# A change to a kernel

A Trainium2 kernel in raw Bass. Each change is traced through the code before it is run; then its result is given, and at the end why.

## The inputs

From the reference program:

~~~python
D_MODEL = 1024
BATCH = 1
SEQ = 256
DEPTH = 2
HEAD_DIM = 64
Q_BLOCK = 128
ROPE_THETA = 10000.0
NORM_EPS = 1e-6
NEG_INF = -1e30
MACARON_WEIGHT = 0.5
FFN_DIM = 2816
MEM_LEN = 256
XA_HEADS = 4
XA_HEAD_DIM = D_MODEL // XA_HEADS
MLA_HEADS = 4
MLA_Q_LORA = 192
MLA_KV_LORA = 128
MLA_NOPE_DIM = 64
MLA_ROPE_DIM = 32
MLA_V_DIM = 64
NSA_HEADS = 4
NSA_CMP_LEN = 32
NSA_CMP_STRIDE = 16
NSA_CMP_HIDDEN = 256
NSA_SEL_LEN = 64
NSA_SEL_BLOCKS = 8
NSA_SEL_Q_BLOCK = 64
NSA_WINDOW = 256
NSA_FORCE_SCORE = 1e4
FOX_HEADS = 4
S5_WIDTH = 256
S5_GROUP = 16
S5_GROUPS = S5_WIDTH // S5_GROUP
S5_STATE = 64
S5_DT_MIN = 1e-3
S5_DT_MAX = 1e-1
N_MIXERS = 4
GROUP_WIDTH = 256
MIX_WIDTH = N_MIXERS * GROUP_WIDTH
MLA_IN = MLA_Q_LORA + MLA_KV_LORA + MLA_ROPE_DIM
NSA_IN = NSA_HEADS * HEAD_DIM + 6 * HEAD_DIM + 3 * NSA_HEADS
FOX_IN = 3 * FOX_HEADS * HEAD_DIM + FOX_HEADS
S5_IN = S5_WIDTH
IN_WIDTH = MLA_IN + NSA_IN + FOX_IN + S5_IN
~~~

The reference program's inputs, by name, type and shape:

~~~text
x: float32 [1, 256, 1024]
mem: float32 [1, 256, 1024]
ffn1_pre_g: float32 [2, 1024]
ffn1_w_gate: float32 [2, 1024, 2816]
ffn1_w_up: float32 [2, 1024, 2816]
ffn1_w_down: float32 [2, 2816, 1024]
ffn1_post_g: float32 [2, 1024]
mix_pre_g: float32 [2, 1024]
mix_w_in: float32 [2, 1024, 2032]
mla_q_norm_g: float32 [2, 192]
mla_w_uq: float32 [2, 192, 384]
mla_kv_norm_g: float32 [2, 128]
mla_w_ukv: float32 [2, 128, 512]
nsa_cmp_pos: float32 [2, 2, 32, 64]
nsa_phi_w1: float32 [2, 2, 2048, 256]
nsa_phi_b1: float32 [2, 2, 256]
nsa_phi_w2: float32 [2, 2, 256, 64]
nsa_gate_b: float32 [2, 12]
fox_f_b: float32 [2, 4]
s5_lambda_re: float32 [2, 16, 64]
s5_lambda_im: float32 [2, 16, 64]
s5_log_dt: float32 [2, 16]
s5_b_re: float32 [2, 16, 64, 16]
s5_b_im: float32 [2, 16, 64, 16]
s5_c_re: float32 [2, 16, 16, 64]
s5_c_im: float32 [2, 16, 16, 64]
s5_d: float32 [2, 16, 16]
s5_glu_w: float32 [2, 256, 256]
s5_glu_b: float32 [2, 256]
mix_group_g: float32 [2, 4, 256]
mix_w_out: float32 [2, 1024, 1024]
mix_post_g: float32 [2, 1024]
xa_pre_g: float32 [2, 1024]
xa_mem_g: float32 [2, 1024]
xa_w_q: float32 [2, 1024, 1024]
xa_w_kv: float32 [2, 1024, 2048]
xa_w_o: float32 [2, 1024, 1024]
xa_post_g: float32 [2, 1024]
ffn2_pre_g: float32 [2, 1024]
ffn2_w_gate: float32 [2, 1024, 2816]
ffn2_w_up: float32 [2, 1024, 2816]
ffn2_w_down: float32 [2, 2816, 1024]
ffn2_post_g: float32 [2, 1024]
~~~

## The kernel

This version passes the check below. Parts that the changes do not touch are left out, as marked.

~~~python
from contextlib import ExitStack
import numpy as np
import concourse.bass as bass
from concourse import mybir
F32 = mybir.dt.float32
F32R = mybir.dt.float32r
ALU = mybir.AluOpType
ACT = mybir.ActivationFunctionType
AX = mybir.AxisListType
DEPTH, S, D, F = 2, 256, 1024, 2816
P = 128
TT = S // P
KT = D // P
UC = 256
UNIT = KT * UC
FU = F // UC
H, HD = 4, 64
MLA_D, MLA_R, MLA_Q, MLA_KV = 96, 32, 192, 128
QK_T = 96
# ... lines 20 to 27 left out
EPS = 1e-6
# ... lines 29 to 37 left out
M_PHI = N_IN
M_K = M_PHI + 4
M_V = M_K + 4
M_OUT = M_V + 4
M_Q = M_OUT + 4
M_O = M_Q + 4
N_MID = M_O + 4
# ... lines 45 to 53 stand in the diff
    global _at
    _at += n
    return _at - n
C_FFN1, C_MIX, C_XA, C_MEM, C_FFN2, C_GRP = (_cols(KT) for _ in range(6))
C_GLUB, C_PHIB, C_QN, C_KVN = _cols(2), _cols(4), _cols(2), _cols(1)
# ... lines 59 to 69 left out
K_MJ, K_MQ, K_HALF = _cols(CH + 1), _cols(NCH), _cols(3)
# ... lines 71 to 86 left out
    for cc, ss, dim in ((K_NCC, K_NSS, HD), (K_MCC, K_MSS, MLA_R)):
# ... lines 88 to 97 left out
def program(nc, x, memory, weights, cols, mats, post, consts, out, mem_scratch):
    ctx = ExitStack()
    with ctx:
# ... lines 101 to 103 left out
        w_hi = [sb(f"w_hi{s}", UNIT, F32R) for s in range(SLOTS)]
        w_lo = [sb(f"w_lo{s}", UNIT, F32R) for s in range(SLOTS)]
# ... lines 106 to 111 left out
        gain = sb("gain", D)
# ... lines 113 to 115 left out
        proj = sb("proj", TT * I_FV)
        mix_out = sb("mix_out", TT * 3 * 256)
# ... lines 118 to 128 left out
        PS = ctx.enter_context(nc.psum_tensor("PS", [P, 8 * 512], F32))
        def bank(b, n=1):
            return PS[:, b * 512:(b + n) * 512]
# ... lines 132 to 136 left out
        mask = con[:, K_MASK:K_MASK + P]
        h3 = v3(h[:, :], "p (t d) -> p t d", t=TT)
# ... lines 139 to 144 stand in the diff
        k_tok = v3(mix_out[:, TT * 384:TT * 768], "p (t h d) -> p t h d", t=TT, h=H)
        vm = v3(v_mla[:, :], "p (t h d) -> p t h d", t=TT, h=H)
# ... lines 147 to 178 left out
        y_ps = v3(PS[:, 0:4 * 512], "p (t d) -> p t d", t=TT)
# ... lines 180 to 194 left out
            assert _t[0] <= 160
            return st[:, _t[0] - n:_t[0]]
# ... lines 197 to 202 stand in the diff
        mx, nb, rc, cumt = (stat(8) for _ in range(4))
        s5_r = stat(TT)
# ... lines 205 to 208 left out
        sem, growth = {}, {}
        def signal(name, per_layer):
            sem[name], growth[name] = ctx.enter_context(nc.semaphore(name)), per_layer
            return name
# ... lines 213 to 226 stand in the diff
                s5_t0_act=1, s5_t0_dve=1, s5_v=1, s5_x=1, s5_y=1, s5_yc=1, s5_ga=1, s5_th=1, s5_g=1,
# ... lines 228 to 236 left out
                grp_xn=1, grp_t=3, xkv_done=8, xq_done=4, xs=4, xmax=4, xexp=4, xp=4, xt=4, xtc=4, xo=4, xoc=4,
        ).items():
# ... lines 239 to 245 stand in the diff
        s_mem = ctx.enter_context(nc.semaphore("mem_rows_in"))
# ... lines 247 to 251 left out
        class Engine:
            def __init__(self, eng, name, l):
                self.e, self.name, self.l, self.k = eng, name, l, 0
            def at(self, name, n):
                return sem[name], self.l * growth[name] + n + (name in CREDIT)
            def step(self, ins):
                ins.then_inc(own[self.name], 1)
                self.k += 1
                self.e.wait_ge(own[self.name], self.l * own_steps[self.name] + self.k)
                if self.name == "pool":
                    self.e.sem_inc(pool_held)
# ... lines 263 to 279 stand in the diff
            return (qn if g in (1, 2) else qa)[0:HALO[g], hh]
# ... lines 281 to 294 left out
        def _(sp):
            sp.dma_start(con[:, :], consts).then_inc(s_con, 16)
            sp.dma_start(work[:, :].rearrange("p (t d) -> p t d", t=TT),
                         memory.rearrange("(t p) d -> p t d", p=P)).then_inc(s_mem, 16)
            sp.dma_start(h3, x.rearrange("(t p) d -> p t d", p=P)).then_inc(x_in, 16)
            sp.dma_start(pcol[:, :], cols[0]).then_inc(s_first, 16)
            sp.dma_start(pmat[:, :], mats[0]).then_inc(s_first, 16)
            with sp.Fori(0, DEPTH) as l:
                E = Engine(sp, "sp", l)
                def load(s, unit):
# ... lines 305 to 324 stand in the diff
                    if m - SLOTS in PHI_M:
                        sp.wait_ge(*E.at(unit_done[s], n))
                    else:
                        sp.wait_ge(*E.at(split_done[s], ns))
                    load(s, 3 * FU + m)
                ffn_loads(1)
        @block.gpsimd
        def _(pool):
            g = nc.gpsimd
            for name in sorted(CREDIT):
                pool.sem_inc(sem[name], 1)
# ... lines 336 to 339 left out
            half = con[:, K_HALF:K_HALF + 1]
            minus1 = con[:, K_HALF + 1:K_HALF + 2]
            pool.wait_ge(b_var, 1)
# ... lines 343 to 350 stand in the diff
                    E.step(g.tensor_tensor(o, a, b, op))
                def ts(o, a, s1, op0, s2=None, op1=ALU.bypass):
                    E.step(g.tensor_scalar(o, a, s1, s2, op0, op1))
                def reduce_angle(a, k, t):
                    ts(k, a, 0.15915494309189535, ALU.mult)
                    ts(k, k, 12582912.0, ALU.add)
                    ts(k, k, 12582912.0, ALU.subtract)
# ... lines 358 to 364 stand in the diff
                tt(lrdt, LR, dt_, ALU.mult)
# ... lines 366 to 379 left out
                pool.sem_inc(pool_held)
# ... lines 381 to 416 left out
                g.tensor_tensor(s_c[1], s_c[1], tc5, ALU.add).then_inc(sem["s5_c_done"], 1)
# ... lines 418 to 435 left out
                for q, src in enumerate((brw, biw)):
                    ts(v3(zone[:, q * 1024:(q + 1) * 1024], "p (g j c) -> p g j c", g=PAIRS, j=CH), src, 1.0, ALU.mult)
                ts(v3(rope_t[:, 0:NCH], "p (g q) -> p g q", g=1), v3(q01, "p (g q) -> p g q", g=1), 1.0, ALU.mult)
                tt(s_mag, bc(r4, 2, NCH), bc(rope_t[:, 0:NCH], 1, PAIRS), ALU.mult)
# ... lines 440 to 448 stand in the diff
                pool.tensor_copy(vn[:, 1, :, 0:HD], pr3[:, :, I_VW:I_VW + HD]).then_inc(sem["nsa_v"], 1)
# ... lines 450 to 461 stand in the diff
            a = nc.scalar
            act.wait_ge(s_mem, 16)
            for t in range(TT):
                i = a.activation(zone[:, t * D:(t + 1) * D], w3[:, t], ACT.Square, accum_out=ss[0][:, t:t + 1])
            i.then_inc(b_ss, 1)
            act.wait_ge(b_t, 1)
            a.activation(zone[:, 0:2048], PS[:, 4 * 512:8 * 512], ACT.Copy).then_inc(b_tc, 1)
# ... lines 469 to 473 left out
            with act.Fori(0, DEPTH) as l:
                E = Engine(act, "act", l)
                def split(s, n, ns, w=UC):
                    act.wait_ge(*E.at(unit_done[s], n))
                    act.wait_ge(*E.at(raw_in[s], n * 16 + 16))
                    o, i = (v3(x_[:, :], "p (k n) -> p k n", n=UC)[:, :, 0:w] for x_ in (w_hi[s], raw[s]))
                    a.activation(o, i, ACT.Copy).then_inc(sem[hi_done[s]], 1)
# ... lines 481 to 491 stand in the diff
                        if k % 2 == 0:
# ... lines 493 to 528 stand in the diff
                with act.Fori(1, FU // 2) as i:
# ... lines 530 to 538 left out
                a.activation(zone[:, 3072:3584], proj[:, 40:552], ACT.Sin, scale=-1.0, bias=quarter)
                a.activation(zone[:, 3584:4096], nsa_q[:, 40:552], ACT.Sin).then_inc(sem["trig_done"], 1)
                with act.Fori(FU // 2, FU - 1) as i:
                    ffn_piece(0, i, False)
# ... lines 543 to 550 stand in the diff
                    s, n, _ = mid(m)
                    act.wait_ge(*E.at(unit_done[s], n + 1))
# ... lines 553 to 564 left out
                s, n, _ = mid(0)
                act.wait_ge(*E.at(unit_done[s], n + 1))
                act.wait_ge(*E.at("s5_w_done", 1))
# ... lines 568 to 579 left out
                for q, (lo, w) in enumerate(((I_CQ, MLA_Q), (I_CKV, MLA_KV))):
                    for t in range(TT):
# ... lines 582 to 588 stand in the diff
                                 ACT.Copy).then_inc(sem["s5_lb_act"], 1)
# ... lines 590 to 598 left out
                for k in range(2):
                    a.activation(cq_t[0:QK_T, k], bank(6)[0:QK_T, k * S:(k + 1) * S], ACT.Copy,
                                 scale=pcol[0:QK_T, C_QN + k:C_QN + k + 1])
                a.activation(ckv_t, bank(7)[:, 0:S], ACT.Copy, scale=pcol[:, C_KVN:C_KVN + 1]).then_inc(sem["mla_t1c"], 1)
# ... lines 603 to 609 left out
                a.activation(vm[:, :, :, 0:HD], kvp[:, :, :, HD:2 * HD], ACT.Copy).then_inc(sem["mla_nope"], 1)
# ... lines 611 to 616 left out
                a.activation(s_tmp[0], bank(4), ACT.Copy).then_inc(sem["s5_yc"], 1)
                act.wait_ge(*E.at("mla_t2", 1))
                a.activation(qk_a[0:MLA_D, 0:H * S], bank(2, 2)[0:MLA_D], ACT.Copy).then_inc(sem["mla_qt"], 1)
                act.wait_ge(*E.at("s5_ga", 1))
                a.activation(s_tmp[2], s_tmp[1], ACT.Tanh, scale=GELU_S).then_inc(sem["s5_th"], 1)
# ... lines 622 to 632 left out
                for i_ in range(2):
                    i = a.activation(s_tmp[1][:, i_ * S:(i_ + 1) * S], bank(5)[:, i_ * S:(i_ + 1) * S], ACT.Tanh,
                                     scale=0.5, bias=half_b[:, i_:i_ + 1])
# ... lines 636 to 638 left out
                a.activation(kc2[0:HD, :], bank(6)[0:HD], ACT.Copy).then_inc(sem["nsa_tc_act"], 1)
# ... lines 640 to 642 left out
                a.activation(gates, gates, ACT.Tanh, scale=0.5).then_inc(sem["gate_th"], 1)
# ... lines 644 to 647 left out
                def attention(g):
# ... lines 649 to 652 left out
                    for hh in range(H):
                        i = a.activation(probs[:, 1024 + hh * P:1024 + (hh + 1) * P], s0[:, hh], ACT.Exp,
                                         scale=SCALE[g], bias=nb[:, 4 + hh:5 + hh])
                    i.then_inc(sem["att_exp"], 1)
                def attention_t(g):
                    act.wait_ge(*E.at("att_t", g + 1))
                    a.activation(probs_t[:, 0:512], bank(5), ACT.Copy).then_inc(sem["att_tc_act"], 1)
                attention(0)
                s, n, _ = mid(8)
                act.wait_ge(*E.at(unit_done[s], n + 1))
                act.wait_ge(*E.at("mem_in", 16))
                for k in range(KT):
                    a.activation(xh3[:, k], zone[:, 2048 + k * S:2048 + (k + 1) * S], ACT.Copy,
                                     scale=pcol[:, C_MEM + k:C_MEM + k + 1]).then_inc(sem["x_hi_done"], 1)
# ... lines 667 to 670 left out
                a.activation(v3(hx2, "p (a n) -> p a n", n=NC_CMP), v3(hx2, "p (a n) -> p a n", n=NC_CMP),
                                 ACT.Tanh, scale=GELU_S).then_inc(sem["phi_th"], 1)
                def evac_kv(m):
                    s, n, _ = mid(m)
                    q = m - M_K
                    act.wait_ge(*E.at(unit_done[s], n + 1))
                    if q == 4:
                        act.wait_ge(*E.at("x_split", FILL[FI_MEM] + KT))
# ... lines 679 to 688 left out
                a.activation(vct[0:NC_CMP], bank(5)[0:NC_CMP, 64:128], ACT.Copy, scale=0.5).then_inc(sem["phi_c"], 1)
                act.wait_ge(*E.at("fox_cum", 1))
                a.activation(ncum, bank(6)[:, 0:S], ACT.Copy,
                                 scale=-1.0 / SCALE[3]).then_inc(sem["fox_nc"], 1)
                act.wait_ge(*E.at("fox_tq", 1))
                a.activation(qk_a[0:HD, 0:H * S], bank(6, 2)[0:HD], ACT.Copy).then_inc(sem["fox_qt"], 1)
# ... lines 695 to 704 left out
                a.activation(probs_t[0:NC_CMP, 0:1024], bank(6, 2)[0:NC_CMP], ACT.Copy).then_inc(sem["cmp_tc"], 1)
# ... lines 706 to 720 left out
                for t in range(TT):
                    for q in range(3):
# ... lines 723 to 729 stand in the diff
                for k in (6, 7):
                    a.activation(xh3[:, k], s_out[:, k - 6], ACT.Copy).then_inc(sem["x_hi_done"], 1)
                for k in range(6):
                    if k % 2 == 0:
                        act.wait_ge(*E.at("grp_t", k // 2 + 1))
                    a.activation(xh3[:, k], rows_of_t[:, k], ACT.Copy, scale=pcol[:, C_GRP + k:C_GRP + k + 1]).then_inc(sem["x_hi_done"], 1)
# ... lines 736 to 743 stand in the diff
                    act.wait_ge(*E.at("xmax", q + 1))
                    for t in range(TT):
                        i = a.activation(probs[:, (q % 2) * 512 + t * S:(q % 2) * 512 + (t + 1) * S],
                                         bank(6 + q % 2)[:, t * S:(t + 1) * S], ACT.Exp, scale=256 ** -0.5,
                                         bias=nb[:, 2 * q + t:2 * q + t + 1],
                                         accum_out=rc[:, 2 * q + t:2 * q + t + 1])
                    i.then_inc(sem["xexp"], 1)
                def xa_out(q):
                    act.wait_ge(*E.at("xo", q + 1))
                    a.activation(work[:, q * 512:(q + 1) * 512], bank(q % 2), ACT.Copy).then_inc(sem["xoc"], 1)
                for q in range(4):
                    m = M_Q + q
# ... lines 756 to 762 stand in the diff
                xa_out(2)
                xa_out(3)
                for q in range(4):
                    act.wait_ge(*E.at("xoc", q + 1))
                    if q == 0:
                        s, n, _ = mid(28)
                        act.wait_ge(*E.at(unit_done[s], n + 1))
# ... lines 770 to 780 stand in the diff
                act.dma_start(pcol[:, :], cols[l + 1]).then_inc(sem["pcol_in"], 16)
                act.dma_start(pmat[:, :], mats[l + 1]).then_inc(sem["pmat_in"], 16)
                ffn_piece(1, 0, False)
                with act.Fori(1, FU - 1) as i:
                    ffn_piece(1, i, False)
# ... lines 786 to 795 stand in the diff
        @block.vector
        def _(dve):
            v = nc.vector
            dve.wait_ge(b_ss, 1)
            v.tensor_scalar(ss[0], ss[0], 1.0 / D, EPS, ALU.mult, ALU.add).then_inc(b_var, 1)
            dve.wait_ge(b_rstd, 1)
            for t in range(TT):
                v.tensor_scalar(w3[:, t], w3[:, t], rstd[0][:, t:t + 1], None, ALU.mult).then_inc(b_xn, 1)
            with dve.Fori(0, DEPTH) as l:
# ... lines 805 to 807 left out
                def stt(o, x_, s_, y_, op0, op1):
                    return v.scalar_tensor_tensor(out=o, in0=x_, scalar=s_, in1=y_, op0=op0, op1=op1)
                def split(s, ns, w=UC):
                    dve.wait_ge(*E.at(hi_done[s], ns + 1))
                    o, i, j = (v3(x_, "p (k n) -> p k n", n=UC)[:, :, 0:w] for x_ in (w_lo[s][:, :], raw[s][:, :], w_f[s]))
                    tt(o, i, j, ALU.subtract).then_inc(sem[split_done[s]], 1)
                def split_mid(m):
# ... lines 815 to 829 stand in the diff
                    for k in range(KT):
                        if k % 2 == 0:
                            dve.wait_ge(*E.at("x_hi_done", FILL[fi] + k + 2))
                        stt(xl3[:, k], rows_of_t[:, k], pcol[:, gc + k:gc + k + 1], x_f[:, k],
# ... lines 834 to 883 stand in the diff
                split_mid(2)
# ... lines 885 to 889 left out
                        i = v.tensor_copy(u_to[32 * j:32 * j + 32, q], u_ps[32 * q:32 * q + 32, :, :, CH - 1 - j])
# ... lines 891 to 898 stand in the diff
                i.then_inc(sem["mla_xn"], 1)
# ... lines 900 to 902 left out
                tt(k_ps[:, :, 0:C2], k_ps[:, :, 0:C2], v3(pmat[:, W_D:W_D + PAIRS * C2], "p (g c) -> p g c",
                                                                g=PAIRS), ALU.add).then_inc(sem["s5_kd"], 1)
# ... lines 905 to 928 left out
                tt(s_x[1][:, :, 1:NCH + 1], tgq[0], tgq[2], ALU.add).then_inc(sem["s5_x"], 1)
# ... lines 930 to 944 left out
                tt(k_tok[:, :, :, HD + R2:], bc(r2[:, :, 0, 0:R2], 2, H), bc(r1[:, :, 0, R2:], 2, H), ALU.add).then_inc(sem["mla_tok"], 1)
# ... lines 946 to 1043 left out
                            x_f[:, k], ALU.mult, ALU.subtract).then_inc(sem["x_split"], 1)
                dve.wait_ge(*E.at("s5_ss", 1))
                v.tensor_scalar(s5_r, bank(0)[:, S:S + TT], 1.0 / 256, EPS, ALU.mult, ALU.add).then_inc(sem["s5_var"], 1)
# ... lines 1047 to 1059 left out
                s, n, _ = mid(M_PHI + 3)
                dve.wait_ge(*E.at(unit_done[s], n + 1))
# ... lines 1062 to 1068 left out
                stt(hx, hx2, 1.0, hx, ALU.add, ALU.mult).then_inc(sem["phi_hid"], 1)
# ... lines 1070 to 1106 left out
                attention_out(2)
                split_mid(23)
# ... lines 1109 to 1116 stand in the diff
                    if n_ % 2 == 0:
                        dve.wait_ge(*E.at("x_hi_done", FILL[FI_MO] + n_ + 2))
                    if k >= 6:
                        i = tt(xl3[:, k], s_out[:, k - 6], x_f[:, k], ALU.subtract)
# ... lines 1121 to 1123 left out
                    i.then_inc(sem["x_split"], 1)
# ... lines 1125 to 1148 left out
                for q in range(4):
                    dve.wait_ge(*E.at("x_hi_done", FILL[FI_XO] + q + 1))
                    tt(x_lo[:, q * 512:(q + 1) * 512], work[:, q * 512:(q + 1) * 512],
# ... lines 1152 to 1160 stand in the diff
                ffn_piece(1, 0, False)
                with dve.Fori(1, FU - 1) as i:
# ... lines 1163 to 1170 left out
        def _(pe):
# ... lines 1172 to 1179 left out
            pe.wait_ge(b_one, 1)
            with pe.Fori(0, DEPTH) as l:
# ... lines 1182 to 1202 stand in the diff
                    if fill is not None:
                        pe.wait_ge(*E.at("x_split", FILL[fill] + KT))
                    for t in range(TT):
                        i = three([((xh3[:, k, t * P:(t + 1) * P], xl3[:, k, t * P:(t + 1) * P]),
                                    (w_hi[s][:, k * UC:k * UC + w], w_lo[s][:, k * UC:k * UC + w]))
                                   for k in range(KT)], o[:, t * UC:t * UC + w])
# ... lines 1209 to 1216 stand in the diff
                                      for w in (w_hi, w_lo))
                            for q in range(2):
                                mm(o[q], ah, wh[q], first and j == 0, False)
# ... lines 1220 to 1225 stand in the diff
                        pe.wait_ge(s_con, 16)
                        pe.wait_ge(*E.at("xn_ready", 2 * p + t + 1))
                        for k in range(KT):
                            i = t_.transpose(rows_of_t[:, k, t * P:(t + 1) * P], w3[:, t, k * P:(k + 1) * P], ident)
                            if t == TT - 1 and k % 2 == 1:
# ... lines 1231 to 1245 stand in the diff
                    ffn_down(f, 0, True, False)
                    with pe.Fori(2, FU) as i:
# ... lines 1248 to 1252 left out
                pe.wait_ge(*E.at("h_done", 0))
# ... lines 1254 to 1256 left out
                def token_unit(m, fill=None):
                    s, n, ns = mid(m)
# ... lines 1259 to 1261 left out
                s, n, ns = mid(0)
# ... lines 1263 to 1265 left out
                pe.wait_ge(*E.at("s5_w_done", 1))
                pe.wait_ge(s_con, 16)
                pe.wait_ge(*E.at("x_split", FILL[FI_MIX] + KT))
# ... lines 1269 to 1372 left out
                def phi_unit(m):
                    s, n, _ = mid(m)
# ... lines 1375 to 1406 left out
                def kv_unit(m):
                    s, n, ns = mid(m)
# ... lines 1409 to 1499 left out
                for q in range(4):
                    s, n, ns = mid(M_OUT + q)
                    pe.wait_ge(*E.at("x_split", FILL[FI_MO] + 2 * q + 2))
                    unit_rows(s, ns, [(xh3[:, k], xl3[:, k]) for k in MO_ORDER[2 * q:2 * q + 2]], q == 0, q == 3)
                pe.wait_ge(*E.at("x_split", FILL[FI_MO] + KT))
                rows_transposed(2)
                def xa_scores(q):
                    pe.wait_ge(*E.at("xq_done", q + 1))
# ... lines 1508 to 1521 left out
                def xa_values(q):
# ... lines 1523 to 1525 left out
                    for d in range(2):
                        for m_ in range(TT):
                            i = mm(bank(q % 2)[:, d * S:(d + 1) * S], xv[:, m_, q * UC + d * P:q * UC + (d + 1) * P],
                                   probs_t[:, (q % 2) * 512 + m_ * S:(q % 2) * 512 + (m_ + 1) * S], m_ == 0, m_ == 1)
# ... lines 1530 to 1536 stand in the diff
                    if q >= 2:
# ... lines 1538 to 1542 left out
                for q in range(4):
                    s, n, ns = mid(M_O + q)
                    pe.wait_ge(*E.at("x_split", FILL[FI_XO] + q + 1))
# ... lines 1546 to 1549 left out
def pack(inputs):
# ... lines 1551 to 1559 left out
        at = l * N_UNITS
# ... lines 1561 to 1595 left out
    for l in range(DEPTH):
        c, m = cols[l], mats[l]
        for base, name in ((C_FFN1, "ffn1_pre_g"), (C_MIX, "mix_pre_g"), (C_XA, "xa_pre_g"),
                           (C_MEM, "xa_mem_g"), (C_FFN2, "ffn2_pre_g"), (C_GRP, "mix_group_g")):
# ... lines 1600 to 1615 left out
        for q in range(G5):
            pair, e = q // 2, q % 2
            rows, at = slice(e * ST5, (e + 1) * ST5), pair * C2 + e * C5
# ... lines 1619 to 1640 left out
~~~

## The check

Each version is built for the chip and then run in the instruction-level simulator with its race detector on. The run must end, and the outputs must be finite and agree with the reference within bounds. A version can fail by a data race, a semaphore race, a deadlock, NaN or inf, wrong values, a read of memory that it has not written, or a refusal by the build. The simulator fills memory that was never written with NaN and refuses most reads of bytes that still belong to an earlier tile.

## Change 1, to the kernel above

~~~diff
--- before.py
+++ after.py
@@ -45,9 +45,14 @@
 SLOTS = 3
 assert N_MID % SLOTS == 0
 MID_N = N_MID // SLOTS
-SLOT_USES = 2 * FU + MID_N
 PHI_M = list(range(M_PHI, M_PHI + 4))
-SPLITS = [SLOT_USES - sum(m % SLOTS == s for m in PHI_M) for s in range(SLOTS)]
+FFN_SLOTS = ((0, 1, 2, 0), (1, 2, 0, 1))
+def mid_slot(m):
+    return (m + 1) % SLOTS
+def ffn_uses(f, s):
+    return sum(n * (s == q) for n, q in zip((FU, FU, FU - 1, 1), FFN_SLOTS[f]))
+SLOT_USES = [ffn_uses(0, s) + MID_N + ffn_uses(1, s) for s in range(SLOTS)]
+SPLITS = [SLOT_USES[s] - sum(mid_slot(m) == s for m in PHI_M) for s in range(SLOTS)]
 N_UNITS = 2 * 3 * FU + N_MID
 _at = 0
 def _cols(n):
@@ -139,6 +144,7 @@
         w3 = v3(work[:, :], "p (t d) -> p t d", t=TT)
         xh3 = v3(x_hi[:, :], "p (k s) -> p k s", k=KT)
         xl3 = v3(x_lo[:, :], "p (k s) -> p k s", k=KT)
+        y_sq_rows = [mix_out[:, 0:D], proj[:, 0:D]]
         pr3 = v3(proj[:, :], "p (t n) -> p t n", t=TT)
         mo = v3(mix_out[:, :], "p (t m h d) -> p t m h d", t=TT, m=3, h=H)
         q_tok = v3(mix_out[:, 0:TT * 384], "p (t h d) -> p t h d", t=TT, h=H)
@@ -197,6 +203,7 @@
         NORMS = 10
         N_PF1, N_QF1, N_PM, N_MLA, N_GRP, N_QM, N_PX, N_QX, N_PF2, N_QF2 = range(NORMS)
         norm_w = [2] * NORMS
+        RSTD = (0, 2, 4, 6, 7, 8, 10, 12, 14, 16)
         norm_w[N_MLA], norm_w[N_GRP] = 4, 6
         ss = [stat(w) for w in norm_w]
         rstd = [stat(w) for w in norm_w]
@@ -213,14 +220,14 @@
         def bc(ap, dim, n):
             a = ap.unsqueeze(dim)
             return a.to_broadcast([n if i == dim else d for i, d in enumerate(a.shape)])
-        raw_in = [signal(f"raw_in{s}", 16 * SLOT_USES) for s in range(SLOTS)]
+        raw_in = [signal(f"raw_in{s}", 16 * SLOT_USES[s]) for s in range(SLOTS)]
         hi_done = [signal(f"hi_done{s}", SPLITS[s]) for s in range(SLOTS)]
         split_done = [signal(f"split_done{s}", SPLITS[s]) for s in range(SLOTS)]
-        unit_done = [signal(f"unit_done{s}", SLOT_USES) for s in range(SLOTS)]
+        unit_done = [signal(f"unit_done{s}", SLOT_USES[s]) for s in range(SLOTS)]
         for name, n in dict(
                 pcol_in=16, pmat_in=16, gain_in=64, mem_in=16,
-                ss_done=NORMS, var_done=NORMS, rstd_done=NORMS, xn_ready=8, xt_ready=16,
-                x_hi_done=52, x_split=52, h_done=4,
+                y_half=4, y_sq=8, h_sq=8, mla_sq=1, grp_sq=1, var_done=2, rstd_done=18, xn_ready=8, xt_ready=16,
+                x_hi_done=52, x_split=52, h_done=8,
                 tanh_done=2 * FU, gated=2 * FU, hid_done=2 * FU, hid_hi_done=2 * FU, hid_split=2 * FU,
                 dt_done=1, expo_ready=1, ang_ready=1, trig_done=1, s5_c_done=1, s5_w_done=1,
                 proj_done=N_IN, s5_u_dve=1, s5_t=1, s5_lb_act=1, s5_lb_dve=1, s5_k=1, s5_kd=1,
@@ -239,7 +246,7 @@
             signal(name, n)
         CREDIT = {"h_done", "hid_done", *unit_done, *split_done}
         own = {e: ctx.enter_context(nc.semaphore(f"{e}_order")) for e in ("act", "dve", "pool")}
-        own_steps = {"act": 1, "dve": 66, "pool": 72}
+        own_steps = {"act": 1, "dve": 66, "pool": 88}
         pool_held = ctx.enter_context(nc.semaphore("pool_held"))
         s_con = ctx.enter_context(nc.semaphore("con_in"))
         x_in = ctx.enter_context(nc.semaphore("x_in"))
@@ -263,17 +270,19 @@
             def end(self):
                 assert self.name not in own_steps or self.k == own_steps[self.name], (self.name, self.k)
         def mid(m):
-            s = m % SLOTS
-            return s, FU + m // SLOTS, FU + m // SLOTS - sum(q % SLOTS == s and q < m for q in PHI_M)
+            s = mid_slot(m)
+            n = ffn_uses(0, s) + sum(mid_slot(q) == s for q in range(m))
+            return s, n, n - sum(mid_slot(q) == s and q < m for q in PHI_M)
         def ffn_base(f):
-            return [(f * (FU + MID_N), f * (SPLITS[s] - FU)) for s in range(SLOTS)]
+            at = [(s, f * (ffn_uses(0, s) + MID_N), f * (SPLITS[s] - ffn_uses(1, s))) for s in FFN_SLOTS[f]]
+            (g, n, ns) = at[0]
+            return [*at[:3], (g, n + FU, ns + FU)]
         FILL = [0, 8, 16, 24, 32, 40, 44]
         FI_F1, FI_MIX, FI_MEM, FI_MO, FI_XA, FI_XO, FI_F2 = range(7)
         MO_ORDER = [6, 7, 0, 1, 2, 3, 4, 5]
         PRE = [(N_PF1, FI_F1, C_FFN1), (N_PM, FI_MIX, C_MIX), (N_PX, FI_XA, C_XA), (N_PF2, FI_F2, C_FFN2)]
         POST = [N_QF1, N_QM, N_QX, N_QF2]
-        Y_DONE = [(unit_done[2], FU), *((unit_done[mid(m)[0]], mid(m)[1] + 1) for m in (M_OUT + 3, M_O + 3)),
-                  (unit_done[2], ffn_base(1)[2][0] + FU)]
+        Y_DONE = [(unit_done[s_], n_ + 1) for s_, n_, _ in (ffn_base(0)[3], mid(M_OUT + 3), mid(M_O + 3), ffn_base(1)[3])]
         SCALE = {0: MLA_D ** -0.5, 1: HD ** -0.5, 2: HD ** -0.5, 3: HD ** -0.5}
         HALO = (MLA_D, HD, HD, HD)
         def head_q(g, hh):
@@ -305,20 +314,20 @@
                     sp.dma_start(raw[s][:, :], weights[l * N_UNITS + unit]).then_inc(sem[raw_in[s]], 16)
                 def ffn_loads(f):
                     base = f * (3 * FU + N_MID)
-                    (_, g0), (_, u0), (_, d0) = ffn_base(f)
-                    sp.wait_ge(*E.at(split_done[0], g0))
-                    load(0, base)
-                    sp.wait_ge(*E.at(split_done[1], u0))
-                    load(1, base + 1)
+                    (g_, _, g0), (u_, _, u0), (d_, _, d0), (z_, _, z0) = ffn_base(f)
+                    sp.wait_ge(*E.at(split_done[g_], g0))
+                    load(g_, base)
+                    sp.wait_ge(*E.at(split_done[u_], u0))
+                    load(u_, base + 1)
                     with sp.Fori(1, FU) as i:
-                        sp.wait_ge(*E.at(split_done[0], g0 + i))
-                        load(0, base + i * 3 - 1)
-                        sp.wait_ge(*E.at(split_done[1], u0 + i))
-                        load(1, base + i * 3)
-                        sp.wait_ge(*E.at(split_done[2], d0 - 1 + i))
-                        load(2, base + i * 3 + 1)
-                    sp.wait_ge(*E.at(split_done[2], d0 + FU - 1))
-                    load(2, base + 3 * FU - 1)
+                        sp.wait_ge(*E.at(split_done[g_], g0 + i))
+                        load(g_, base + i * 3 - 1)
+                        sp.wait_ge(*E.at(split_done[u_], u0 + i))
+                        load(u_, base + i * 3)
+                        sp.wait_ge(*E.at(split_done[d_], d0 - 1 + i))
+                        load(d_, base + i * 3 + 1)
+                    sp.wait_ge(*E.at(split_done[z_], z0))
+                    load(z_, base + 3 * FU - 1)
                 ffn_loads(0)
                 for m in range(N_MID):
                     s, n, ns = mid(m)
@@ -343,8 +352,15 @@
             g.tensor_tensor(rstd[0], ss[0], half.to_broadcast([P, 2]), ALU.pow).then_inc(b_rstd, 1)
             with pool.Fori(0, DEPTH) as l:
                 E = Engine(pool, "pool", l)
-                def norm_rstd(n):
-                    pool.wait_ge(*E.at("var_done", n + 1))
+                def row_rstd(n, name, at):
+                    for t in range(TT):
+                        pool.wait_ge(*E.at(name, at + t + 1))
+                        pool.sem_inc(pool_held)
+                        c_ = slice(t, t + 1)
+                        ts(ss[n][:, c_], ss[n][:, c_], EPS, ALU.add)
+                        g.tensor_tensor(rstd[n][:, c_], ss[n][:, c_], half, ALU.pow).then_inc(sem["rstd_done"], 1)
+                def norm_rstd(n, k):
+                    pool.wait_ge(*E.at("var_done", k + 1))
                     pool.sem_inc(pool_held)
                     g.tensor_tensor(rstd[n], ss[n], half.to_broadcast([P, norm_w[n]]), ALU.pow).then_inc(sem["rstd_done"], 1)
                 def tt(o, a, b, op):
@@ -358,7 +374,7 @@
                     for part in (6.28125, 1.9350051879882812e-3, 3.0199159819567e-7):
                         ts(t, k, part, ALU.mult)
                         tt(a, a, t, ALU.subtract)
-                norm_rstd(N_PF1)
+                row_rstd(N_PF1, "h_sq", 0)
                 LR, LI = pcol[:, C_LR:C_LR + PAIRS], pcol[:, C_LI:C_LI + PAIRS]
                 pool.wait_ge(*E.at("dt_done", 1))
                 pool.sem_inc(pool_held)
@@ -440,9 +456,9 @@
                 pool.memset(s_x[0][:, :, 0:1], 0.0)
                 pool.memset(s_x[1][:, :, 0:1], 0.0)
                 pool.memset(s_t0, 0.0).then_inc(sem["s5_w_done"], 1)
-                norm_rstd(N_QF1)
-                norm_rstd(N_PM)
-                norm_rstd(N_MLA)
+                row_rstd(N_QF1, "y_sq", 0)
+                row_rstd(N_PM, "h_sq", 2)
+                norm_rstd(N_MLA, 0)
                 pool.wait_ge(*E.at("proj_done", 6))
                 pool.sem_inc(pool_held)
                 pool.tensor_copy(vn[:, 0, :, 0:HD], pr3[:, :, I_VSL:I_VSL + HD])
@@ -450,12 +466,12 @@
                 pool.wait_ge(*E.at("s5_var", 1))
                 pool.sem_inc(pool_held)
                 g.tensor_tensor(s5_r, s5_r, half.to_broadcast([P, TT]), ALU.pow).then_inc(sem["s5_rstd"], 1)
-                norm_rstd(N_GRP)
-                norm_rstd(N_QM)
-                norm_rstd(N_PX)
-                norm_rstd(N_QX)
-                norm_rstd(N_PF2)
-                norm_rstd(N_QF2)
+                norm_rstd(N_GRP, 1)
+                row_rstd(N_QM, "y_sq", 2)
+                row_rstd(N_PX, "h_sq", 4)
+                row_rstd(N_QX, "y_sq", 4)
+                row_rstd(N_PF2, "h_sq", 6)
+                row_rstd(N_QF2, "y_sq", 6)
                 E.end()
         @block.scalar
         def _(act):
@@ -481,11 +497,21 @@
                 def split_mid(m):
                     s, n, ns = mid(m)
                     split(s, n, ns, IN_W[m] if m < N_IN else UC)
-                def row_squares(n, rows, needs, junk):
-                    act.wait_ge(*E.at(*needs))
-                    for t in range(TT):
-                        i = a.activation(junk[:, t], rows[:, t], ACT.Square, accum_out=ss[n][:, t:t + 1])
-                    i.then_inc(sem["ss_done"], 1)
+                def y_squares(q):
+                    for t in range(TT):
+                        if t == 0:
+                            act.wait_ge(*E.at("y_half", q + 1))
+                        else:
+                            act.wait_ge(*E.at(*Y_DONE[q]))
+                        if q == 0 and t == 1:
+                            act.wait_ge(*E.at("s5_w_done", 1))
+                        a.activation(y_sq_rows[t], y_ps[:, t], ACT.Square, scale=D ** -0.5,
+                                     accum_out=ss[POST[q]][:, t:t + 1]).then_inc(sem["y_sq"], 1)
+                def h_squares(p):
+                    for t in range(TT):
+                        act.wait_ge(*E.at("h_done", 2 * p - (TT - 1 - t) if p else 0))
+                        a.activation(w3[:, t], h3[:, t], ACT.Square, scale=D ** -0.5,
+                                     accum_out=ss[PRE[p][0]][:, t:t + 1]).then_inc(sem["h_sq"], 1)
                 def fill_hi(p):
                     n, fi, gc = PRE[p]
                     for k in range(KT):
@@ -493,36 +519,32 @@
                             act.wait_ge(*E.at("xt_ready", 4 * p + k // 2 + 1))
                         a.activation(xh3[:, k], rows_of_t[:, k], ACT.Copy, scale=pcol[:, gc + k:gc + k + 1]).then_inc(sem["x_hi_done"], 1)
                 def ffn_piece(f, i, last):
-                    (g, gs), (u, us), (d, ds) = ffn_base(f)
+                    (g_, g, gs), (u_, u, us), (d_, d, ds), _ = ffn_base(f)
                     if not isinstance(i, int) or i > 0:
-                        split(2, d - 1 + i, ds - 1 + i)
-                        act.wait_ge(*E.at(unit_done[2], d - 1 + i))
+                        split(d_, d - 1 + i, ds - 1 + i)
+                        act.wait_ge(*E.at(unit_done[d_], d - 1 + i))
                         act.wait_ge(*E.at("hid_done", f * FU + i))
                         a.activation(hid_hi[:, :], f_hid, ACT.Copy).then_inc(sem["hid_hi_done"], 1)
                     if not last:
-                        split(0, g + 1 + i, gs + 1 + i)
-                    elif f == 0:
-                        split_mid(0)
-                    act.wait_ge(*E.at(unit_done[0], g + 1 + i))
+                        split(g_, g + 1 + i, gs + 1 + i)
+                    act.wait_ge(*E.at(unit_done[g_], g + 1 + i))
                     a.activation(f_th, bank(4), ACT.Tanh, scale=0.5).then_inc(sem["tanh_done"], 1)
                     if not last:
-                        split(1, u + 1 + i, us + 1 + i)
-                    elif f == 0:
-                        split_mid(1)
+                        split(u_, u + 1 + i, us + 1 + i)
                 def ffn_tail(f):
-                    (_, _), (_, _), (d, ds) = ffn_base(f)
-                    split(2, d + FU - 1, ds + FU - 1)
-                    act.wait_ge(*E.at(unit_done[2], d + FU - 1))
+                    _, _, (d_, d, _), (z_, z, zs) = ffn_base(f)
+                    split(z_, z, zs)
+                    act.wait_ge(*E.at(unit_done[d_], d + FU - 1))
                     act.wait_ge(*E.at("hid_done", f * FU + FU))
                     a.activation(hid_hi[:, :], f_hid, ACT.Copy).then_inc(sem["hid_hi_done"], 1)
                 def load_gain(n):
-                    act.wait_ge(*E.at("h_done", n))
+                    act.wait_ge(*E.at("h_done", 2 * n))
                     act.dma_start(gain[:, :], post[l * 4 + n].unsqueeze(0).to_broadcast([P, D])) \
                        .then_inc(sem["gain_in"], 16)
+                h_squares(0)
                 split(0, 0, 0)
+                fill_hi(0)
                 split(1, 0, 0)
-                row_squares(N_PF1, h3, ("h_done", 0), w3)
-                fill_hi(0)
                 load_gain(0)
                 a.activation(dt_, pcol[:, C_LDT:C_LDT + PAIRS], ACT.Exp).then_inc(sem["dt_done"], 1)
                 ffn_piece(0, 0, False)
@@ -543,8 +565,10 @@
                     act.wait_ge(s_con, 16)
                 ffn_piece(0, FU - 1, True)
                 ffn_tail(0)
-                row_squares(N_QF1, y_ps, Y_DONE[0], w3)
-                row_squares(N_PM, h3, ("h_done", 1), w3)
+                split_mid(0)
+                split_mid(1)
+                y_squares(0)
+                h_squares(1)
                 fill_hi(1)
                 load_gain(1)
                 def evac(m):
@@ -582,7 +606,7 @@
                         at = q * 2 * MLA_Q + t * w
                         i = a.activation(nsa_q[:, at:at + w], pr3[:, t, lo:lo + w], ACT.Square,
                                          accum_out=ss[N_MLA][:, 2 * q + t:2 * q + t + 1])
-                i.then_inc(sem["ss_done"], 1)
+                i.then_inc(sem["mla_sq"], 1)
                 act.wait_ge(*E.at("s5_t", 1))
                 act.wait_ge(*E.at("s5_k", 1))
                 a.activation(zone[:, 0:1024], bank(4, 2),
@@ -723,7 +747,7 @@
                         i = a.activation(probs[:, (t * 3 + q) * 256:(t * 3 + q + 1) * 256],
                                          mix_out[:, (t * 3 + q) * 256:(t * 3 + q + 1) * 256],
                                          ACT.Square, accum_out=ss[N_GRP][:, t * 3 + q:t * 3 + q + 1])
-                i.then_inc(sem["ss_done"], 1)
+                i.then_inc(sem["grp_sq"], 1)
                 s, n, _ = mid(20)
                 act.wait_ge(*E.at(unit_done[s], n + 1))
                 act.wait_ge(*E.at("s5_out", 1))
@@ -736,8 +760,8 @@
                 for m in range(21, 25):
                     if m >= 22:
                         split_mid(m + 2)
-                row_squares(N_QM, y_ps, Y_DONE[1], w3)
-                row_squares(N_PX, h3, ("h_done", 2), w3)
+                y_squares(1)
+                h_squares(2)
                 fill_hi(2)
                 load_gain(2)
                 def xa_exp(q):
@@ -756,7 +780,7 @@
                     split_mid(m + 2)
                     s, n, _ = mid(m)
                     act.wait_ge(*E.at(unit_done[s], n + 1))
-                    a.activation(proj[:, q * 512:(q + 1) * 512], bank(4 + m % 2), ACT.Copy).then_inc(sem["xq_done"], 1)
+                    a.activation(proj[:, q * 512:(q + 1) * 512], bank(4 + q % 2), ACT.Copy).then_inc(sem["xq_done"], 1)
                     xa_exp(q)
                     if q >= 2:
                         xa_out(q - 2)
@@ -770,11 +794,10 @@
                     a.activation(x_hi[:, q * 512:(q + 1) * 512], work[:, q * 512:(q + 1) * 512], ACT.Copy).then_inc(sem["x_hi_done"], 1)
                 split_mid(31)
                 split_mid(32)
-                (g2, gs2), (u2, us2), _ = ffn_base(1)
-                split(0, g2, gs2)
-                split(1, u2, us2)
-                row_squares(N_QX, y_ps, Y_DONE[2], w3)
-                row_squares(N_PF2, h3, ("h_done", 3), w3)
+                split(*ffn_base(1)[0])
+                split(*ffn_base(1)[1])
+                y_squares(2)
+                h_squares(3)
                 fill_hi(3)
                 load_gain(3)
                 act.wait_ge(*E.at("x_split", FILL[FI_F2] + KT))
@@ -786,10 +809,10 @@
                     act.wait_ge(s_con, 16)
                 ffn_piece(1, FU - 1, True)
                 ffn_tail(1)
-                row_squares(N_QF2, y_ps, Y_DONE[3], w3)
+                y_squares(3)
                 act.wait_ge(*E.at("pcol_in", 16))
                 act.wait_ge(*E.at("pmat_in", 16))
-                act.wait_ge(*E.at("h_done", 4))
+                act.wait_ge(*E.at("h_done", 8))
                 act.wait_ge(s_con, 16)
             act.dma_start(out.rearrange("(t p) d -> p t d", p=P), h3).then_inc(out_stored, 16)
             act.wait_ge(out_stored, 16)
@@ -815,15 +838,13 @@
                     s, n, ns = mid(m)
                     split(s, ns, IN_W[m] if m < N_IN else UC)
                 def variance(n, parts):
-                    dve.wait_ge(*E.at("ss_done", n + 1))
                     for (a_, b_), w in parts:
                         i = v.tensor_scalar(ss[n][:, a_:b_], ss[n][:, a_:b_], 1.0 / w, EPS, ALU.mult, ALU.add)
                     i.then_inc(sem["var_done"], 1)
                 def normed_rows(p):
                     n = PRE[p][0]
-                    variance(n, [((0, 2), D)])
-                    dve.wait_ge(*E.at("rstd_done", n + 1))
-                    for t in range(TT):
+                    for t in range(TT):
+                        dve.wait_ge(*E.at("rstd_done", RSTD[n] + t + 1))
                         v.tensor_scalar(w3[:, t], h3[:, t], rstd[n][:, t:t + 1], None, ALU.mult).then_inc(sem["xn_ready"], 1)
                 def fill_lo(p):
                     n, fi, gc = PRE[p]
@@ -834,50 +855,47 @@
                                 ALU.mult, ALU.subtract).then_inc(sem["x_split"], 1)
                 def post_norm(q, weight):
                     n = POST[q]
-                    variance(n, [((0, 2), D)])
-                    dve.wait_ge(*E.at("rstd_done", n + 1))
                     dve.wait_ge(*E.at("gain_in", 16 * (q + 1)))
                     for t in range(TT):
-                        E.step(stt(w3[:, t], y_ps[:, t], rstd[n][:, t:t + 1], gain[:, :], ALU.mult, ALU.mult))
-                        i = stt(h3[:, t], w3[:, t], weight, h3[:, t], ALU.mult, ALU.add)
-                    i.then_inc(sem["h_done"], 1)
-                    dve.wait_ge(*E.at("h_done", q + 1))
+                        dve.wait_ge(*E.at("y_sq", 2 * q + t + 1))
+                        E.step(stt(w3[:, t], y_ps[:, t], weight, gain[:, :], ALU.mult, ALU.mult))
+                        dve.wait_ge(*E.at("rstd_done", RSTD[n] + t + 1))
+                        stt(h3[:, t], w3[:, t], rstd[n][:, t:t + 1], h3[:, t], ALU.mult, ALU.add).then_inc(sem["h_done"], 1)
+                    dve.wait_ge(*E.at("h_done", 2 * q + 2))
                 def ffn_piece(f, i, last):
-                    (g, gs), (u, us), (d, ds) = ffn_base(f)
+                    (g_, g, gs), (u_, u, us), (d_, d, ds), (z_, _, zs) = ffn_base(f)
                     if not isinstance(i, int) or i > 0:
-                        split(2, ds - 1 + i)
+                        split(d_, ds - 1 + i)
                         dve.wait_ge(*E.at("hid_hi_done", f * FU + i))
                         tt(hid_lo[:, :], f_hid, hid_f, ALU.subtract).then_inc(sem["hid_split"], 1)
                     if not last:
-                        split(0, gs + 1 + i)
-                    elif f == 0:
-                        split_mid(0)
+                        split(g_, gs + 1 + i)
                     dve.wait_ge(*E.at("tanh_done", f * FU + 1 + i))
                     stt(f_t, f_th, 1.0, bank(4), ALU.add, ALU.mult).then_inc(sem["gated"], 1)
+                    if last:
+                        split(z_, zs)
                     dve.wait_ge(*E.at("gated", f * FU + 1 + i))
-                    dve.wait_ge(*E.at(unit_done[1], u + 1 + i))
+                    dve.wait_ge(*E.at(unit_done[u_], u + 1 + i))
                     if not isinstance(i, int) or i > 0:
                         dve.wait_ge(*E.at("hid_split", f * FU + i))
                     stt(f_hid, f_t, 0.5, bank(5), ALU.mult, ALU.mult).then_inc(sem["hid_done"], 1)
                     if not last:
-                        split(1, us + 1 + i)
-                    elif f == 0:
-                        split_mid(1)
+                        split(u_, us + 1 + i)
                 def ffn_tail(f):
-                    ds = ffn_base(f)[2][1]
-                    split(2, ds + FU - 1)
                     dve.wait_ge(*E.at("hid_hi_done", f * FU + FU))
                     tt(hid_lo[:, :], f_hid, hid_f, ALU.subtract).then_inc(sem["hid_split"], 1)
+                normed_rows(0)
                 split(0, 0)
+                fill_lo(0)
                 split(1, 0)
-                normed_rows(0)
-                fill_lo(0)
                 ffn_piece(0, 0, False)
                 with dve.Fori(1, FU - 1) as i:
                     ffn_piece(0, i, False)
                     dve.wait_ge(s_con, 16)
                 ffn_piece(0, FU - 1, True)
                 ffn_tail(0)
+                split_mid(0)
+                split_mid(1)
                 post_norm(0, 0.5)
                 normed_rows(1)
                 fill_lo(1)
@@ -891,8 +909,9 @@
                 i.then_inc(sem["s5_u_dve"], 1)
                 split_mid(3)
                 split_mid(4)
+                dve.wait_ge(*E.at("mla_sq", 1))
                 variance(N_MLA, [((0, 2), MLA_Q), ((2, 4), MLA_KV)])
-                dve.wait_ge(*E.at("rstd_done", N_MLA + 1))
+                dve.wait_ge(*E.at("rstd_done", RSTD[N_MLA] + 1))
                 for q, (lo, w) in enumerate(((I_CQ, MLA_Q), (I_CKV, MLA_KV))):
                     i = tt(pr3[:, :, lo:lo + w], pr3[:, :, lo:lo + w],
                            bc(rstd[N_MLA][:, 2 * q:2 * q + 2], 2, w), ALU.mult)
@@ -1109,8 +1128,9 @@
                 attention_max(3)
                 attention_copy(3)
                 attention_out(3)
+                dve.wait_ge(*E.at("grp_sq", 1))
                 variance(N_GRP, [((0, 6), 256)])
-                dve.wait_ge(*E.at("rstd_done", N_GRP + 1))
+                dve.wait_ge(*E.at("rstd_done", RSTD[N_GRP] + 1))
                 m6 = v3(mix_out[:, :], "p (a n) -> p a n", a=6)
                 tt(m6, m6, bc(rstd[N_GRP], 2, 256), ALU.mult).then_inc(sem["grp_xn"], 1)
                 for n_, k in enumerate(MO_ORDER):
@@ -1152,9 +1172,8 @@
                            x_hi[:, q * 512:(q + 1) * 512].bitcast(F32), ALU.subtract).then_inc(sem["x_split"], 1)
                 split_mid(31)
                 split_mid(32)
-                (_, gs2), (_, us2), _ = ffn_base(1)
-                split(0, gs2)
-                split(1, us2)
+                for s, _, ns in ffn_base(1)[:2]:
+                    split(s, ns)
                 post_norm(2, 1.0)
                 normed_rows(3)
                 fill_lo(3)
@@ -1182,21 +1201,22 @@
                 E = Engine(pe, "pe", l)
                 def mm(o, a_, b_, first, last):
                     return t_.matmul(o, a_, b_, start=first, stop=last)
-                def three(terms, o):
+                def three(terms, o, first=True, last=True):
                     n = len(terms)
                     for q, ((ah, al), (bh, bl_)) in enumerate(terms):
-                        mm(o, ah, bh, q == 0, False)
+                        mm(o, ah, bh, first and q == 0, False)
                         mm(o, ah, bl_, False, False)
-                        i = mm(o, al, bh, False, q == n - 1)
+                        i = mm(o, al, bh, False, last and q == n - 1)
                     return i
                 def unit_feature(s, n, ns, o, fill=None):
                     pe.wait_ge(*E.at(split_done[s], ns + 1))
-                    if fill is not None:
-                        pe.wait_ge(*E.at("x_split", FILL[fill] + KT))
                     for j in range(2):
-                        i = three([((w_hi[s][:, k * UC + j * P:k * UC + (j + 1) * P],
-                                     w_lo[s][:, k * UC + j * P:k * UC + (j + 1) * P]), (xh3[:, k], xl3[:, k]))
-                                   for k in range(KT)], o[:, j * S:(j + 1) * S])
+                        for k in range(KT):
+                            if fill is not None and j == 0 and k % 2 == 0:
+                                pe.wait_ge(*E.at("x_split", FILL[fill] + k + 2))
+                            i = three([((w_hi[s][:, k * UC + j * P:k * UC + (j + 1) * P],
+                                         w_lo[s][:, k * UC + j * P:k * UC + (j + 1) * P]), (xh3[:, k], xl3[:, k]))],
+                                      o[:, j * S:(j + 1) * S], k == 0, k == KT - 1)
                     i.then_inc(sem[unit_done[s]], 1)
                 def unit_tokens(s, n, ns, o, w, fill=None):
                     pe.wait_ge(*E.at(split_done[s], ns + 1))
@@ -1209,8 +1229,8 @@
                     i.then_inc(sem[unit_done[s]], 1)
                 def unit_rows(s, ns, tiles, first, last):
                     pe.wait_ge(*E.at(split_done[s], ns + 1))
-                    for j, (xh, xl) in enumerate(tiles):
-                        for t in range(TT):
+                    for t in range(TT):
+                        for j, (xh, xl) in enumerate(tiles):
                             ah, al = xh[:, t * P:(t + 1) * P], xl[:, t * P:(t + 1) * P]
                             o = [y_ps[:, t, q * 512:(q + 1) * 512] for q in range(2)]
                             wh, wl = ([w[s][:, j * D + q * 512:j * D + (q + 1) * 512] for q in range(2)]
@@ -1220,6 +1240,8 @@
                                 mm(o[q], ah, wl[q], False, False)
                             for q in range(2):
                                 i = mm(o[q], al, wh[q], False, last and j == 1)
+                        if last and t == 0:
+                            i.then_inc(sem["y_half"], 1)
                     i.then_inc(sem[unit_done[s]], 1)
                 def rows_transposed(p):
                     for t in range(TT):
@@ -1231,15 +1253,19 @@
                                 i.then_inc(sem["xt_ready"], 1)
                 hid_tiles = [(hid_hi[:, j * S:(j + 1) * S], hid_lo[:, j * S:(j + 1) * S]) for j in range(2)]
                 def ffn_up(f, i):
-                    (g, gs), (u, us), _ = ffn_base(f)
+                    (g_, g, gs), (u_, u, us), _, _ = ffn_base(f)
                     fill = (FI_F1, FI_F2)[f] if isinstance(i, int) and i == 0 else None
                     pe.wait_ge(*E.at("hid_done", f * FU + i))
-                    unit_feature(0, g + i, gs + i, bank(4), fill)
-                    unit_feature(1, u + i, us + i, bank(5))
+                    unit_feature(g_, g + i, gs + i, bank(4), fill)
+                    unit_feature(u_, u + i, us + i, bank(5))
                 def ffn_down(f, i, first, last):
-                    d, ds = ffn_base(f)[2]
+                    d_, _, ds = ffn_base(f)[2]
+                    if last:
+                        (d_, _, ds), i_ = ffn_base(f)[3], 0
+                    else:
+                        i_ = i
                     pe.wait_ge(*E.at("hid_split", f * FU + 1 + i))
-                    unit_rows(2, ds + i, hid_tiles, first, last)
+                    unit_rows(d_, ds + i_, hid_tiles, first, last)
                 def ffn(f):
                     ffn_up(f, 0)
                     ffn_up(f, 1)
@@ -1530,7 +1556,7 @@
                     i.then_inc(sem["xo"], 1)
                 for q in range(4):
                     s, n, ns = mid(M_Q + q)
-                    unit_feature(s, n, ns, bank(4 + (M_Q + q) % 2), FI_XA if q == 0 else None)
+                    unit_feature(s, n, ns, bank(4 + q % 2), FI_XA if q == 0 else None)
                     xa_scores(q)
                     if q >= 1:
                         xa_transposed(q - 1)
~~~

### Trace

**Step 1. Hunks in order.**
- Slot tables: FFN units use `FFN_SLOTS`, mid units `(m + 1) % SLOTS`; `SLOT_USES` becomes per slot, and `SPLITS` follows it.
- `y_sq_rows`: new scratch in `mix_out[:, 0:D]` and `proj[:, 0:D]`.
- `RSTD` offsets and the semaphore table: `ss_done` goes; `y_half`, `y_sq`, `h_sq`, `mla_sq`, `grp_sq` come; `h_done` is 8, `rstd_done` 18, `var_done` 2. Pool steps go from 72 to 88.
- `mid`, `ffn_base`, `Y_DONE`, `ffn_loads`: new slots and counts.
- Pool: `row_rstd`, one column at a time.
- ACT: `y_squares`, `h_squares`, FFN slots, later `split_mid(0)`/`(1)`.
- DVE: per-row norms, `post_norm` with rstd applied second, z split in the last piece.
- PE: `unit_feature` waits per pair of k; `unit_rows` is t-outer with `y_half`; the xa bank is `4 + q % 2`.

**Step 2. Slot arithmetic.** FU = 11. `ffn_uses(0, s)` gives 12, 11, 10; `ffn_uses(1, s)` gives 10, 12, 11. Each sums to 33 = 3·FU. The printed M_ constants and `split_mid(32)` point to N_MID = 33 and MID_N = 11, so SLOT_USES is 33, 34, 32. `ffn_base(0)` is (0,0,0), (1,0,0), (2,0,0), z (0,11,11). For f = 1, n is 22 in slot 1, 21 in slot 2 and 23 in slot 0; z is slot 1, n = 33. The z entry reuses the slot of `at[0]`, and both tuples have equal first and fourth entries.

**Step 3. Is a raw slot overwritten early?** Mid 0 is slot 1, ns = 11: its load waits for 11 splits plus the credit, so u10 is split. Mid 1 is slot 2, ns = 10: d9 split. Mid 2 is slot 0, ns = 12: z split. In `ffn_loads`, i = 1 loads g1, u1, d0; i = 10 loads g10, u10, d9; then z waits for `z0 = g0 + 11`, all g splits. Before FFN 1, slot 1 held mid 30, slot 2 mid 31, slot 0 mid 32, and the bases count those splits. A phi predecessor is caught by `if m - SLOTS in PHI_M`, since same-slot units stay three apart. In the next layer g0 finds slot 0 last used by d9 and u0 finds slot 1 last used by z. The slots are consistent.

**Step 4. Does the FFN tail deadlock?** Last piece, i = 10: ACT splits d9, copies hid_hi, waits for g10, posts tanh. DVE posts `gated`, then `split(z_, zs)` waits for `hi_done`. ACT's `ffn_tail` supplies it at once: its split needs g10 done and z loaded, and nothing from DVE's later `hid_done`. DVE then writes `f_hid`. ACT waits for ten downs; PE's down 9 needs `hid_split` 10 and d9's split, both issued before. PE's last down uses `i_ = 0` in z and `hid_split` 11, which the DVE tail gives. `split_mid(0)` needs u10 done, `split_mid(1)` needs d9 done. No cycle.

**Step 5. Start of a layer.** ACT runs `h_squares(0)`, `split(0,0,0)`, `fill_hi(0)`, `split(1,0,0)`; DVE runs `normed_rows(0)`, `split(0,0)`, `fill_lo(0)`, `split(1,0)`. Each DVE wait has its ACT producer (for `rstd_done`, posted by Pool, the `h_sq` that feeds Pool) earlier in ACT's order, and `fill_hi` waits only for PE transposes fed by `normed_rows`. The FFN 1 entry works alike: g needs mid 30 done and u needs mid 31 done, while the y wait comes after.

**Step 6. Bank 4 while fills run.** PE now starts `bank(4)` after `x_split` FILL+2. Rows k = 0, 1 lie in the first 512 columns of the transposed rows. If those occupy banks 4 to 7 (their definition is left out), bank 4 is the one released: DVE's subtraction follows ACT's `x_hi_done` for the same pair. k = 2..7 lie in banks 5 to 7. Bank 5 is written only by the next unit, after k = 6 has waited for all 8. With M_Q = 25 the old xa formula would have put q = 0 in bank 5 with pair 2, 3 still unread; the new `4 + q % 2` puts it in bank 4, and ACT's read changes equally. PE reuses bank 4 at q = 2 after `xq_done`. The banks of `xa_transposed` are left out.

**Step 7. Accumulation flags.** In `three(..., k == 0, k == KT - 1)` only the first matmul of each j has start, as before; j = 1 clears the bank's bits after j = 0 is complete, which the Trainium skill's PSUM page makes harmless. In `unit_rows`, `first and j == 0` fires once per bank for each t.

**Step 8. `y_half` and PSUM collisions.** `y_half` sits on the last t = 0 matmul, and the TensorE page has matmuls complete in program order, so banks 0, 1 are final. ACT reads them while PE writes banks 2, 3. DVE reads t only after `y_sq` 2q+t+1, so while DVE reads banks 0, 1, ACT reads 2, 3. Four `last` calls per layer match growth 4. The collision question closes on `y_sq`.

**Step 9. Scratch rows.** Is `mix_out` or `proj` still live? For q = 0, t = 1, which writes `proj`, waits for `s5_w_done`, posted by pool's last preparation write. Pool reaches that before `row_rstd(N_QF1)`, so this wait makes no cycle. No printed pool line of that phase uses `mix_out`; some operands are left out. For q = 1 the group rows were transposed before M_OUT; for q = 2 PE has finished reading `proj` queries; at q = 3 neither is used. Next layer's pool first waits for `h_sq`, posted after ACT's q = 3 squares.

**Step 10. w3 and h.** `post_norm` writes w3[t] with the step wait, reads it, then posts `h_done` 2q+t+1. `h_squares(p)` waits for 2p−1 then 2p, before overwriting w3[t]. `normed_rows` writes w3[t] after `rstd_done`, downstream of `h_sq`. Layer 1 waits for 8+1 = 9, everything. `load_gain(n)` waits for 2n, both gain reads done.

**Step 11. Norm counts and values.** Pool order PF1, QF1, PM, MLA, GRP, QM, PX, QX, PF2, QF2 yields offsets 0, 2, 4, 6, 7, 8, 10, 12, 14, 16: equal to `RSTD`, total 18. Eight `row_rstd` calls of two steps add 16: 88. Scale 1/32 squared gives the mean; EPS is added on pool, then pow with the [P,1] `half`. `ts` is defined before the first call. y·weight·gain·rstd + h is the former product. Columns t and t+1 of ss are disjoint. `variance` lost its wait, and both callers gained `mla_sq` or `grp_sq`.

**Step 12. Weighing.** No fault is found. The riskiest access is PE's early write of bank 4, closed by `FILL[fill] + k + 2` together with `bank(4 + q % 2)`; next is the early write of `mix_out` at q = 0, whose pool neighbours are partly unseen. The forecast is that the version passes.

Verdict before the run: it passes the check (chance of passing: 82 in 100).

### Result

The version passed the check.

## Why change 1 passed

A near version failed with a data race:

~~~text
PsumBankConflict: PSUM bank conflict (core 0): PE WRITE(PS) and the earlier DVE READ(PS) both use PSUM bank 4, partitions 0-31, and nothing orders them: the earlier instruction is DVE instruction #8 and engine PE is only synchronized with DVE instructions through #7.
[cut]
~~~

From that version to this one:

~~~diff
--- before.py
+++ after.py
@@ -781,5 +781,5 @@
                     s, n, _ = mid(m)
                     act.wait_ge(*E.at(unit_done[s], n + 1))
-                    a.activation(proj[:, q * 512:(q + 1) * 512], bank(4 + m % 2), ACT.Copy).then_inc(sem["xq_done"], 1)
+                    a.activation(proj[:, q * 512:(q + 1) * 512], bank(4 + q % 2), ACT.Copy).then_inc(sem["xq_done"], 1)
                     xa_exp(q)
                     if q >= 2:
@@ -1213,6 +1213,6 @@
                     for j in range(2):
                         for k in range(KT):
-                            if fill is not None and j == 0:
-                                pe.wait_ge(*E.at("x_split", FILL[fill] + k + 1))
+                            if fill is not None and j == 0 and k % 2 == 0:
+                                pe.wait_ge(*E.at("x_split", FILL[fill] + k + 2))
                             i = three([((w_hi[s][:, k * UC + j * P:k * UC + (j + 1) * P],
                                          w_lo[s][:, k * UC + j * P:k * UC + (j + 1) * P]), (xh3[:, k], xl3[:, k]))],
@@ -1557,5 +1557,5 @@
                 for q in range(4):
                     s, n, ns = mid(M_Q + q)
-                    unit_feature(s, n, ns, bank(4 + (M_Q + q) % 2), FI_XA if q == 0 else None)
+                    unit_feature(s, n, ns, bank(4 + q % 2), FI_XA if q == 0 else None)
                     xa_scores(q)
                     if q >= 1:
~~~

The weakest place is PE's early start on `bank(4)`. The transposed rows of k = 0 and 1 are still being read there by DVE's `fill_lo`. The old code waited for `FILL[fill] + KT`, all eight subtractions. The passing version waits for `FILL[fill] + k + 2` at even k, so its first matmul into bank 4 follows both reads.

The near version waited for `FILL[fill] + k + 1`. At k = 0 that covers one subtraction, so PE may write while the k = 1 subtraction reads the other half of the bank. The message fits: PE writes bank 4, DVE #8 reads it, and PE knows only #7. Counting printed DVE instructions from 1 (three before the loop, two norms, one split) makes #7 and #8 likely the k = 0 and 1 subtractions.

The deciding rule is the PSUM page's and the message's: two engines must not touch one bank and quadrant unordered, even at different columns.

Banks 5 to 7 are safe because the next unit starts only after k = 6 has waited for 8. The xa unit needs bank 4 as well: M_Q = 25, so the old `4 + (M_Q + q) % 2` could start in bank 5 before rows 2 and 3 were subtracted (the near version kept that formula, but its message concerns bank 4 only).

On a chip. No chip run of this version is shown, and a pass in the simulator leaves that open.

The trace in hindsight. The forecast was right. Step 6 decided it: it paired the `FILL[fill] + k + 2` wait with bank 4 and also found why the xa bank had to change. Recounted and agreeing: slot uses 33, 34, 32; `RSTD` offsets ending at 16, total 18; Pool steps 72 + 16 = 88; M_Q = 25. Step 6 guessed that the transposed rows fill banks 4 to 7; the near message confirms a DVE read in bank 4, and the pass fits the rest. Step 9 rested on left-out lines for Pool operands in `mix_out` and for the group transposes; the simulator pass settles that doubt in the simulator only.

To carry over. When a full wait before a PSUM write is split into per-piece waits, count how many pieces share the bank about to be written, and check that the first wait covers every read of that bank by another engine.
